# A change to a kernel

A Trainium2 kernel in raw Bass. Each change is traced through the code before it is run; then its result is given, and at the end why.

## The inputs

From the reference program:

~~~python
D_MODEL = 1024
BATCH = 1
SEQ = 1024
DEPTH = 1
DEC_BATCH = 8
DEC_SEQ = 1
PAST_LEN = 8192
PAGE_SIZE = 128
MIX_WIDTH = D_MODEL
A_WIDTH = 3 * MIX_WIDTH // 8
A_HEADS = 4
A_HEAD_DIM = A_WIDTH // A_HEADS
CHUNK = 128
B_WIDTH = 3 * MIX_WIDTH // 8
B_BLOCKS = 8
B_BLOCK_DIM = B_WIDTH // B_BLOCKS
CONV_WIDTH = 4
LRU_C = 8.0
C_WIDTH = MIX_WIDTH - A_WIDTH - B_WIDTH
C_HEADS = 4
C_HEAD_DIM = C_WIDTH // C_HEADS
N_MEM = 256
IN_WIDTH = 3 * A_WIDTH + 2 * B_WIDTH + 2 * C_WIDTH
EPS = 1e-6
kernel_name = "hymba_gmlp_rglru_memxattn_step"
_drawn_inputs = setup_inputs
def setup_inputs(seed: int = 0) -> dict:
    key = jax.random.key(seed)
    ks = jax.random.split(key, 32)
    f32 = jnp.float32
    nrm = lambda k, s, sc: jax.random.normal(k, s, f32) * sc
    a_init = jax.random.uniform(ks[20], (DEPTH, B_WIDTH), f32, 0.9, 0.999)
    return {
        "x_prompt": nrm(ks[0], (BATCH, SEQ, D_MODEL), 1.0),
        "x_sample": nrm(ks[1], (DEC_BATCH, DEC_SEQ, D_MODEL), 1.0),
        "mem_prompt": nrm(ks[2], (BATCH, N_MEM, D_MODEL), 1.0),
        "cache_mem_k": nrm(ks[3], (DEPTH, DEC_BATCH, N_MEM, C_HEADS, C_HEAD_DIM), 1.0),
        "cache_mem_v": nrm(ks[4], (DEPTH, DEC_BATCH, N_MEM, C_HEADS, C_HEAD_DIM), 1.0),
        "state_conv": nrm(ks[5], (DEPTH, DEC_BATCH, CONV_WIDTH - 1, B_WIDTH), 1.0),
        "state_h": nrm(ks[6], (DEPTH, DEC_BATCH, B_WIDTH), 0.5),
        "g_pre": 1.0 + nrm(ks[7], (DEPTH, D_MODEL), 0.02),
        "g_post": 1.0 + nrm(ks[8], (DEPTH, D_MODEL), 0.02),
        "w_in": nrm(ks[9], (DEPTH, D_MODEL, IN_WIDTH), D_MODEL ** -0.5),
        "w_out": nrm(ks[10], (DEPTH, MIX_WIDTH, D_MODEL), MIX_WIDTH ** -0.5),
        "g_v": 1.0 + nrm(ks[11], (DEPTH, A_WIDTH), 0.02),
        "w_s": nrm(ks[12], (DEPTH, A_HEADS, CHUNK, CHUNK), CHUNK ** -0.5),
        "b_s": 1.0 + nrm(ks[13], (DEPTH, A_HEADS, CHUNK), 0.02),
        "w_conv": nrm(ks[14], (DEPTH, CONV_WIDTH, B_WIDTH), CONV_WIDTH ** -0.5),
        "b_conv": nrm(ks[15], (DEPTH, B_WIDTH), 0.01),
        "w_a": nrm(ks[16], (DEPTH, B_BLOCKS, B_BLOCK_DIM, B_BLOCK_DIM), B_BLOCK_DIM ** -0.5),
        "b_a": nrm(ks[17], (DEPTH, B_WIDTH), 0.01),
        "w_x": nrm(ks[18], (DEPTH, B_BLOCKS, B_BLOCK_DIM, B_BLOCK_DIM), B_BLOCK_DIM ** -0.5),
        "b_x": nrm(ks[19], (DEPTH, B_WIDTH), 0.01),
        "lru_lambda": jnp.log(a_init) - jnp.log1p(-a_init),
        "g_mem": 1.0 + nrm(ks[21], (DEPTH, D_MODEL), 0.02),
        "w_mk": nrm(ks[22], (DEPTH, D_MODEL, C_WIDTH), D_MODEL ** -0.5),
        "w_mv": nrm(ks[23], (DEPTH, D_MODEL, C_WIDTH), D_MODEL ** -0.5),
    }
def setup_inputs(seed=0):
    import zlib
    import numpy as np
    out = dict(_drawn_inputs(seed))
    spreads = {}
    factors = {'g_post': 38.735,
     'g_v': 25.641,
     'b_s': 45.084,
     'b_a': 22.797,
     'b_x': 8.0,
     'g_mem': 20.508,
     'cache_mem_k': 3.904,
     'cache_mem_v': 3.118}
    for name, (base, spread) in spreads.items():
        noise = np.random.default_rng([zlib.crc32(name.encode()), seed]).standard_normal(out[name].shape)
        drawn = base * np.exp(spread * noise) if base else spread * noise
        out[name] = __import__('jax').numpy.asarray(drawn.astype(out[name].dtype))
    for name, factor in factors.items():
        out[name] = (out[name] * factor).astype(out[name].dtype)
    return out
~~~

## The kernel

This version passes the check below. Parts that the changes do not touch are left out, as marked.

~~~python
from contextlib import ExitStack
import numpy as np
import concourse.bass as bass
from concourse import mybir
F = mybir.dt.float32
R = mybir.dt.float32r
ALU = mybir.AluOpType
ACT = mybir.ActivationFunctionType
AX = mybir.AxisListType
P = 128
DM = 1024
NT, NS = 1024, 8
TT = NT + NS
KT = DM // P
# ... lines 15 to 18 left out
NROW = 6
F0 = NROW * P
FN = TT - F0
F_BANKS = (2, 5, 6, 7)
# ... lines 23 to 25 left out
NH, HD = 4, 64
AH, AD = 4, 96
AW = AH * AD
LRU_C = 8.0
T_Q, T_GC, T_XB, T_V, T_GA, T_GB, T_U, N_TILES = 0, 2, 4, 7, 10, 13, 16, 19
# ... lines 31 to 33 left out
for _name, _n in (("g_pre", 8), ("g_mem", 8), ("w_conv", 12), ("b_conv", 3), ("b_a", 3), ("b_x", 3),
                  ("lam", 3), ("st_conv", 72), ("st_h", 24), ("b_s", 4), ("g_post", 8)):
    PAR[_name] = _at
    _at += _n
N_PAR = _at
K_ORDER = [6, 7, 3, 4, 0, 1, 2, 5]
# ... lines 40 to 50 stand in the diff
XG = 4
GD, GS = 3 * P, 5 * 32
GW = GD + GS + P
class Tally:
    def __init__(self, eng, sem):
# ... lines 56 to 61 left out
    def link(self, ins):
        self.mark(ins)
        self.wait()
def build(nc, d):
    with ExitStack() as ctx:
# ... lines 67 to 71 left out
        with nc.sbuf_tensor("w_stage", [P, 2, DM], F) as w_stage:
            pass
        w_stage_r, w_hi = sb("w_stage_r", [P, 2, DM], R), sb("w_hi", [P, 2, DM], R)
        with nc.sbuf_tensor("w_lo_f", [P, 2, DM], F) as w_lo_f:
            pass
        w_lo = sb("w_lo", [P, 2, DM], R)
        with nc.sbuf_tensor("rstdB", [P, TT], F) as rstdB:
            pass
        rstdB_r = sb("rstdB_r", [P, TT], R)
        probs = sb("probs", [P, TT])
        with nc.sbuf_tensor("kv", [P, TT], F) as kvf:
# ... lines 83 to 85 left out
        with nc.sbuf_tensor("gate_w", [P, 2, GW], F) as gate_w:
            pass
        gw_lo, gw_hi = sb("gw_lo", [P, 2, GW], R), sb("gw_hi", [P, 2, GW], R)
        rows = sb("rows", [P, AW + 8])
        with nc.sbuf_tensor("wsT", [P, AH, P], F) as wsT:
            pass
        wsT_r = sb("wsT_r", [P, AH, P], R)
        with nc.sbuf_tensor("spread", [P, 2 * DM], F) as spread, nc.sbuf_tensor("cache", [P, 4, 512], F) as cache:
# ... lines 94 to 97 left out
        eps = sb("eps", [P, 1])
        fix = kvf[:, 0:4 * P].rearrange("p (t n) -> p t n", t=2)
        ones = kvf[:, 4 * P:5 * P]
# ... lines 101 to 109 left out
        sy, ry, sl = sb("sy", [P, 4]), sb("ry", [P, 2]), sb("sl", [P, 2])
        sst = sb("sst", [32, 4])
        h_last = sb("h_last", [P, 3, NS + 1])
        ps = ctx.enter_context(nc.psum_tensor("ps", [P, 8, 512], F))
        with nc.sbuf_tensor("mixT", [P, KT, TT], F) as mixT, \
             nc.sbuf_tensor("zT", [P, 11, TT], F) as zT, \
             nc.sbuf_tensor("x_ring", [P, 2, TT], F) as x_ring, \
             nc.sbuf_tensor("probsT", [P, TT], F) as probsT:
            pass
        with nc.sbuf_tensor("mixT_r", [P, KT, TT], R) as mixT_r, nc.sbuf_tensor("zT_r", [P, 11, TT], R) as zT_r:
# ... lines 120 to 136 left out
        z_r, x_r = over("z_r", Z0 + 8 * TT, [P, 3 * TT]), over("x_r", XR0, [P, 2 * TT])
# ... lines 138 to 157 left out
        y_f = mixT[:, :, F0:TT]
        x_f = zf[:, 8 * TT:8 * TT + KT * FN].rearrange("p (k n) -> p k n", k=KT)
        sq_f = probsT[:, 0:3 * FN].rearrange("p (s n) -> p s n", s=3)
        sum_f, rstd_f = kvf[:, 0:FN], kvf[:, 5 * P:5 * P + FN]
        y_out = zf[:, 5 * TT:5 * TT + 2 * DM].rearrange("p (c n) -> p c n", c=2)
        g_post = zf[:, 7 * TT:7 * TT + DM]
# ... lines 164 to 170 left out
        of_low = [t[:, :, :].rearrange("p a b -> p (a b)")[:, 0:n * FN].rearrange("p (k n) -> p k n", k=n)
                  for t, n in ((gw_lo, 5), (gw_hi, 3))]
        wo_hi, wo_lo = x_hi, x_lo
        zw = zf[:, TT:TT + 4 * DM].rearrange("p (c n) -> p c n", c=4)
        zw_r = zT_r[:, :, :].rearrange("p a b -> p (a b)")[:, TT:TT + 4 * DM].rearrange("p (c n) -> p c n", c=4)
# ... lines 176 to 178 left out
        left, right = slice(0, 512), slice(512, DM)
# ... lines 180 to 183 left out
        T_AT = {1: (0, left), 3: (0, right), 2: (2, right), 4: (2, left)}
        def t_hi(t, j):
            if t == 1:
                return halves_of((zT_r[:, 0, 0:DM], rstdB_r[:, 0:DM])[j])
            if t == 2:
                return halves_of(w_stage_r[:, j, :])
            return (wo_hi if t == 3 else wo_lo)[:, 2 * j:2 * j + 2, right]
# ... lines 191 to 206 stand in the diff
        memT_in = [sem(f"memT_in{i}") for i in range(4)]
        wm_in = [sem(f"wm_in{i}") for i in range(4)]
        ktile_in = [sem(f"ktile_in{k}") for k in range(KT)]
        w_in = [sem(f"w_in{i}") for i in range(2)]
        x_in = [sem(f"x_in{i}") for i in range(2)]
# ... lines 212 to 215 left out
        y_stored = [sem(f"y_stored{i}") for i in range(2)]
        kv_stored, conv_stored, side_stored, vs_stored = map(sem, (
            "kv_stored", "conv_stored", "side_stored", "vs_stored"))
        const_set, w_masked, wlo_done, qc_done, xsq_done, whi_done, xhi_done = map(sem, (
            "const_set", "w_masked", "wlo_done", "qc_done", "xsq_done", "whi_done", "xhi_done"))
# ... lines 221 to 230 left out
        z_done, z_used, rstdp_done = map(sem, ("z_done", "z_used", "rstdp_done"))
# ... lines 232 to 237 left out
        gate_done, gate_used, vt_done, vt_used = map(sem, ("gate_done", "gate_used", "vt_done", "vt_used"))
# ... lines 239 to 241 left out
        ysq_half, yg_half, y_last, x_free = map(sem, ("ysq_half", "yg_half", "y_last", "x_free"))
        traw_done, thi_done, tlo_done, sraw_done, fhi_done, flo_done = map(sem, (
            "traw_done", "thi_done", "tlo_done", "sraw_done", "fhi_done", "flo_done"))
        prod_done, snap_done, cadd_done, y5_done = map(sem, ("prod_done", "snap_done", "cadd_done", "y5_done"))
        ofhi_done, oflo_done, f_done, fsq_done, f_out, fsum_done, froot_done, yf_ready, xf_in = map(sem, (
# ... lines 247 to 257 left out
        wohi_done, wo_done, ohi_done, o_done = map(sem, ("wohi_done", "wo_done", "ohi_done", "o_done"))
        firsthi_done, first_done = sem("firsthi_done"), sem("first_done")
        y_done, ysq_done, yms_done, yroot_done, y_used, y_ready = map(sem, (
# ... lines 261 to 264 left out
        def _(sp):
# ... lines 266 to 287 left out
                sp.dma_start(mixT[:, k, :], d["xT"][:, k, :]).then_inc(ktile_in[k], 16)
# ... lines 289 to 362 left out
            sp.dma_start(d["o_h"], h_last[:, :, :]).then_inc(side_stored, 16)
            def load_x(c, u):
                sp.dma_start(x_ring[:, u, 0:DM], d["x_all"][c * P:(c + 1) * P, :]).then_inc(x_in[u], 16)
            sp.wait_ge(b_done, 3)
            load_x(0, 1)
            load_x(1, 0)
            sp.dma_start(g_post, d["g_post"].partition_broadcast(P)).then_inc(tables_in, 16)
            def store_y(c):
                sp.dma_start(d["o_y"][c * P:(c + 1) * P, :], y_of(c)).then_inc(y_stored[1 - c % 2], 16)
            for c in range(NPLAIN):
# ... lines 373 to 385 stand in the diff
                sp.dma_start(d["o_y"][4 * P:5 * P, cols], y_of(4, cols)).then_inc(y_stored[1], 16)
            sp.wait_ge(y_stored[0], 16 * 3)
            sp.wait_ge(y_stored[1], 16 * 4)
            sp.wait_ge(kv_stored, 16)
            sp.wait_ge(conv_stored, 48)
            sp.wait_ge(side_stored, 48)
            sp.wait_ge(vs_stored, 16)
        @block.tensor
        def _(pe):
            def parts(g, slot, k, cols, x, bank):
                wk = slice(k * P, (k + 1) * P)
                for n, (w, xx) in enumerate(((w_hi, x_hi), (w_hi, x_lo), (w_lo, x_hi))):
# ... lines 398 to 400 left out
            def gemm(m, g, slot, between=None):
                if g == 0:
                    pe.wait_ge(wlo_done, m + 1)
                pe.wait_ge(z_used, g + 1 if isinstance(m, int) and m == 2 else m * 3 + (g - 2))
                last_use = isinstance(m, int) and m == N_TILES - 1 and g == NG - 1
# ... lines 406 to 591 left out
            for g in range(NG):
                gemm(15 + (g + 1) // 3, (g + 1) % 3, 1 - (g + 1) // 3)
                for c in range(3 * g, 3 * g + 3):
# ... lines 595 to 597 left out
                    elif c == 2:
# ... lines 599 to 611 left out
            def project(c, u, first=False):
                if not first:
                    pe.wait_ge(o_done, c)
                for x, k in enumerate(K_ORDER):
                    if first:
                        pe.wait_ge(first_done, x // 2 + 1)
# ... lines 618 to 628 stand in the diff
                for part, (o, w) in enumerate(((o_hi, wo_hi), (o_hi, wo_lo), (o_lo, wo_hi))):
                    last = pe.matmul(ps[:, 3 * u + n, :], o[:, u, ok], w[:, k, cols],
                                     start=(x == 0 and part == 0), stop=(x == KT - 1 and part == 2))
                return last
            pe.wait_ge(gate_used, 18)
            project(0, 1, first=True)
            def of_lo(k):
                return of_low[0][:, k, :] if k < 5 else of_low[1][:, k - 5, :]
            def project_features(n):
                bank, rows_n = F_BANKS[n % 4], slice(n * P, (n + 1) * P)
                if n >= 4:
                    pe.wait_ge(fsq_done, n - 3)
                    pe.wait_ge(f_out, n - 3)
                for x, k in enumerate(K_ORDER):
                    for part, (w, o) in enumerate(((wo_hi, of_hi[:, k, :]), (wo_hi, of_lo(k)), (wo_lo, of_hi[:, k, :]))):
# ... lines 644 to 658 stand in the diff
                for k in range(KT // 2):
                    hi, lo = form_hi[f][:, k, :], form_lo[f][:, k, :]
                    for part, (o, w) in enumerate(((hi, w_hi_of(k)), (hi, w_lo_of(k)), (lo, w_hi_of(k)))):
                        last = pe.matmul(ps[:, PROD_BANK[PRODUCT[form]], :], o, w, start=(k == 0 and part == 0),
                                         stop=(k == KT // 2 - 1 and part == 2))
                last.then_inc(prod_done, 1)
            def block_of(t, row, cols):
                return lambda k: t[:, 4 * row + k, cols]
            def t_high(t):
                return lambda k: t_hi(t, k // 2)[:, k % 2, :]
# ... lines 669 to 689 stand in the diff
                    hi, lo = form_hi[f][:, k, :], form_lo[f][:, k, :]
                    high, low = wo_hi[:, 4 + k, cols], wo_lo[:, 4 + k, cols]
                    for part, (o, w) in enumerate(((hi, high), (hi, low), (lo, high))):
                        last = pe.matmul(ps[:, bank, 0:256], o, w, start=(k == 0 and part == 0),
                                         stop=(k == KT // 2 - 1 and part == 2))
                last.then_inc(prod_done, 1)
        @block.scalar
        def _(act):
            own = Tally(act, act_own)
            def split_w(m, slot, arrived):
# ... lines 700 to 702 left out
                act.activation(w_hi[:, slot, :], w_stage[:, slot, :], ACT.Copy).then_inc(whi_done, 1)
# ... lines 704 to 707 left out
            for m in range(2):
                act.activation(w_hi[:, m, 0:WF], w_first[:, m, :], ACT.Copy).then_inc(wfirsthi_done, 1)
            act.wait_ge(par_in, 16)
            def high_x_groups(k):
                for g in range(NG):
                    cols = slice(g * GN, (g + 1) * GN)
                    act.activation(x_hi[:, k, cols], mixT[:, k, cols], ACT.Copy, scale=pc("g_pre", k)).then_inc(xghi_done, 1)
# ... lines 715 to 717 left out
            for k in range(2, KT):
                if k < 4:
                    act.wait_ge(w_in[k - 2], 16)
                    act.activation(w_hi[:, k - 2, WF:DM], w_stage[:, k - 2, WF:DM], ACT.Copy).then_inc(whi_done, 1)
# ... lines 722 to 737 left out
            for i in range(4):
# ... lines 739 to 743 left out
                if i == 1:
# ... lines 745 to 747 left out
                    for g in range(NG):
                        act.wait_ge(rstdp_done, g + 1)
                        act.activation(rstdB[:, g * GN:(g + 1) * GN], ps[:, 5 + g, 0:GN], ACT.Sqrt, scale=1.0 / DM,
                                       bias=eps[:, :]).then_inc(root_done, 1)
# ... lines 752 to 769 left out
            for src in range(2):
                for hh in range(2):
                    r, to = slice(hh * HD, (hh + 1) * HD), (hh + src) % 2
                    act.activation(k_hh[to * HD:(to + 1) * HD, hh, :, :],
                                   ps[r, 5, :].rearrange("p (t n) -> p t n", t=2), ACT.Copy,
                                   scale=-HD ** -0.5).then_inc(khi_done, 1)
# ... lines 776 to 783 left out
            def attention(s, u, after=None):
# ... lines 785 to 797 left out
                for h in range(NH):
                    act.activation(probs[:, h * NM:(h + 1) * NM], probs[:, h * NM:(h + 1) * NM], ACT.Copy,
                                   scale=rsum[:, h:h + 1]).then_inc(pn_done, 1)
# ... lines 801 to 835 left out
            def gate_sigmoids(j, g):
                for gate, (dst, bias) in enumerate(((s_rs[j], "b_a"), (s_is[j], "b_x"))):
                    n = (j * 3 + g) * 2 + gate
                    act.wait_ge(gate_done, n + 1)
                    act.activation(dst[:, g * GN:(g + 1) * GN], ps[:, 3 + n % 3, 0:GN], ACT.Sigmoid,
                                   bias=pc(bias, j)).then_inc(gate_used, 1)
# ... lines 842 to 910 left out
            def first_high_o(i):
                k = FIRST_PARTS[i]
                act.activation(o_hi[:, 1, :].rearrange("p (k n) -> p k n", k=KT)[:, k, :], mixT[:, k, 0:P],
                               ACT.Copy).then_inc(firsthi_done, 1)
            act.wait_ge(z_done, 3 * (N_TILES - 1))
# ... lines 916 to 919 left out
            act.wait_ge(z_used, 3 * (N_TILES - 2) + 1)
            first_high_o(2)
            place(2)
            def split_o(c0, slot):
                act.activation(o_hi[:, slot, :].rearrange("p (k n) -> p k n", k=KT),
                               mixT[:, :, c0:c0 + P], ACT.Copy).then_inc(ohi_done, 1)
            def y_stats(c, u):
                act.wait_ge(y_done, c + 1)
                if c > 0:
                    act.wait_ge(ysq_done, c)
                act.activation(probs[:, 0:DM].rearrange("p (a b) -> p a b", a=2), ps[:, 3 * u:3 * u + 2, :],
                               ACT.Square, accum_out=sy[:, u:u + 1]).then_inc(ysq_done, 1)
                act.wait_ge(ysq_done, c + 1)
                act.activation(ry[:, u:u + 1], sy[:, u:u + 1], ACT.Sqrt, scale=1.0 / DM,
                               bias=eps[:, :]).then_inc(yroot_done, 1)
            for n, k in enumerate(K_ORDER):
# ... lines 936 to 938 left out
                else:
                    act.wait_ge(z_done, 3 * N_TILES)
                act.activation(wo_hi[:, k, 0:DM], wo_source(n), ACT.Copy).then_inc(wohi_done, 1)
                if n == 3:
                    act.wait_ge(b_done, 3)
                    act.wait_ge(z_used, 3 * (N_TILES - 1) + 1)
                    first_high_o(3)
            split_o(P, 0)
            act.wait_ge(z_used, 3 * N_TILES)
# ... lines 948 to 958 stand in the diff
                if n >= 3:
                    act.wait_ge(fsum_done, max(1, n - 3))
                act.activation(sq_f[:, n % 3, :], part, ACT.Square).then_inc(fsq_done, 1)
                act.activation(y_f[:, n, :], part, ACT.Copy, scale=pc("g_post", n)).then_inc(f_out, 1)
            def t_highs(t, j, made):
# ... lines 964 to 1037 stand in the diff
            def low_w(m, slot):
                pool.wait_ge(whi_done, m + 1)
                pool.tensor_tensor(w_lo[:, slot, :], w_stage[:, slot, :], w_hi[:, slot, :].bitcast(F),
                                   ALU.subtract).then_inc(wlo_done, 1)
            pool.memset(ones[:, :], 1.0).then_inc(const_set, 1)
            pool.memset(ident[:, :], 0.0).then_inc(const_set, 1)
            pool.wait_ge(const_set, 2)
            pool.affine_select(out=ident[:, :], in_=ident[:, :], compare_op=ALU.not_equal, fill=1.0, base=0,
                               pattern=[[-1, P]], channel_multiplier=1).then_inc(const_set, 1)
            pool.wait_ge(const_set, 3)
            for mt in range(MT):
                z = v_z[mt][:, :, :].rearrange("p (t o) n -> p o t n", t=2)
                for odd in range(2):
                    pool.tensor_scalar(z[:, 1, :, 2 * HD:3 * HD] if odd else z[:, 0, :, 0:HD],
                                       ones[:, :].rearrange("p (t n) -> p t n", t=2), 0.0, None,
                                       ALU.mult).then_inc(const_set, 1)
            pool.memset(eps[:, :], EPS).then_inc(const_set, 1)
            pool.memset(ones_r.bitcast(F), 1.0).then_inc(const_set, 1)
            pool.wait_ge(wlo_done, 2)
            low_w(2, 0)
            for i in range(4):
                kk = slice(2 * i, 2 * i + 2)
                pool.wait_ge(mhi_done, 2 * i + 2)
                pool.tensor_tensor(w_mem_lo[:, kk, :], w_mem[:, kk, :], w_mem_hi[:, kk, :].bitcast(F),
                                   ALU.subtract).then_inc(wmlo_done, 1)
# ... lines 1063 to 1074 left out
            for s in range(NCH):
# ... lines 1076 to 1082 left out
                for hh in range(2):
                    r, to = slice(hh * HD, (hh + 1) * HD), slice((1 - hh) * HD, (2 - hh) * HD)
# ... lines 1085 to 1151 left out
        def _(dve):
            own = Tally(dve, dve_own)
# ... lines 1154 to 1296 left out
            def convolve(j):
# ... lines 1298 to 1304 left out
                def first():
# ... lines 1306 to 1509 left out
            def finish(c, u, stored):
                dve.wait_ge(yroot_done, c + 1)
                own.link(dve.reciprocal(ry[:, u:u + 1], ry[:, u:u + 1]))
                if stored is not None:
                    dve.wait_ge(y_stored[u], stored)
                dve.scalar_tensor_tensor(y_out[:, u, :].rearrange("p (a b) -> p a b", a=2), ps[:, 3 * u:3 * u + 2, :],
                                         ry[:, u:u + 1], g_post.rearrange("p (a b) -> p a b", a=2),
                                         ALU.mult, ALU.mult).then_inc(y_used, 1)
            def add_squares(n):
                dve.wait_ge(fsq_done, n + 1)
                if n > 1:
                    dve.wait_ge(fsum_done, n - 1)
                dve.tensor_tensor(sum_f, sq_f[:, 0, :] if n == 1 else sum_f, sq_f[:, n % 3, :],
                                  ALU.add).then_inc(fsum_done, 1)
            def t_raw(t, j, after=None):
                if after is not None:
                    dve.wait_ge(traw_done, after)
                to = wo_raw[T_AT[t][0] + j][:, :, T_AT[t][1]]
                a, b = {1: (wo_raw[j][:, :, right], wo_raw[j][:, :, left]),
                        3: (wo_raw[2 + j][:, :, right], wo_raw[j][:, :, right]),
                        2: (wo_raw[2 + j][:, :, right], wo_raw[j][:, :, left]),
                        4: (wo_raw[2 + j][:, :, left], wo_raw[2 + j][:, :, right])}[t]
                dve.tensor_tensor(to, a, b, ALU.subtract).then_inc(traw_done, 1)
            def t_lows(t, j, highs):
                at, cols = T_AT[t]
# ... lines 1535 to 1546 stand in the diff
                dve.wait_ge(prod_done, n + 1)
                if added is not None:
                    dve.wait_ge(cadd_done, added)
                dve.tensor_tensor(to, blocks(ps[:, PROD_BANK[n], :]), other, ALU.add).then_inc(cadd_done, 1)
            dve.wait_ge(wohi_done, KT)
            dve.wait_ge(wo_done, KT)
            for t in (1, 3):
                for j in range(2):
                    t_raw(t, j)
# ... lines 1556 to 1631 stand in the diff
            scale_part(1)
# ... lines 1633 to 1639 stand in the diff
_OUTS = {"o_y": [F0, DM], "o_yT": [P, KT, FN], "o_kv": [P, MT, 512], "o_conv": [P, 3, 3 + NS], "o_st": [P, 72],
         "o_h": [P, 3, 1 + NS], "o_vs": [NS, AW]}
def kernel(**inputs):
    import concourse.bacc as bacc
    from concourse.bass_utils import run_bass_kernel_spmd
# ... lines 1645 to 1653 left out
    cols = np.concatenate([w_in[:, cuts[n]:cuts[n] + P * t] for n, t in order], axis=1)
    w_tiles = cols.reshape(KT, P, N_TILES, P).transpose(2, 1, 0, 3).reshape(N_TILES, P, DM)
# ... lines 1656 to 1679 left out
        "xT": tiles(x_all.T),
# ... lines 1681 to 1712 left out
~~~

## The check

Each version is built for the chip and then run in the instruction-level simulator with its race detector on. The run must end, and the outputs must be finite and agree with the reference within bounds. A version can fail by a data race, a semaphore race, a deadlock, NaN or inf, wrong values, a read of memory that it has not written, or a refusal by the build. The simulator fills memory that was never written with NaN and refuses most reads of bytes that still belong to an earlier tile.

## Change 1, to the kernel above

~~~diff
--- before.py
+++ after.py
@@ -40,11 +40,13 @@
 FIRST_PARTS = (slice(6, 8), slice(3, 5), slice(0, 2), slice(2, 6, 3))
 MIX_BANKS = (6, 7, 4)
 SPATIAL_BANKS = (6, 7, 4, 5, 3, 4, 6, 7)
-NPLAIN = 4
+NPLAIN = 2
 NPROD = 7
-FORM = {"a22": 0, "a12": 1, "s1": 2, "a11": 3, "s2": 4, "s3": 5, "s4": 6}
-PRODUCT = {"a11": 0, "s2": 1, "s1": 2, "s3": 3, "a22": 4, "s4": 5, "a12": 6}
-PROD_BANK = (5, 6, 7, 3, 4, 2, 0)
+FORM = {"a11": 0, "s2": 1, "s1": 2, "s3": 3, "a22": 4, "s4": 5, "a12": 6,
+        "a22b": 7, "a12b": 8, "a11b": 9, "s1b": 10, "s2b": 11, "s3b": 12, "s4b": 13}
+PRODUCT = {form: n for n, form in enumerate(("a11", "s2", "s1", "s3", "a22", "s4", "a12",
+                                             "a11b", "s2b", "s1b", "s3b", "a22b", "s4b", "a12b"))}
+PROD_BANK = (5, 6, 7, 3, 4, 2, 0) * 2
 LAST_BANKS = (0, 1)
 NPAIR = NCH // 2
 WARM = 11
@@ -191,16 +193,22 @@
         def blocks(t):
             return t.rearrange("p (k n) -> p k n", k=KT // 2)
         gw_flat = gw_lo[:, :, :].rearrange("p a b -> p (a b)")
-        form_hi = [blocks(gw_flat[:, 0:512]), blocks(gw_hi[:, :, :].rearrange("p a b -> p (a b)")[:, 0:512]), mixT_r[:, 0:4, 0:P],
-                   blocks(w_hi[:, 1, left]), blocks(w_hi[:, 1, right]), mixT_r[:, 0:4, P:2 * P],
-                   blocks(gw_hi[:, :, :].rearrange("p a b -> p (a b)")[:, 3 * FN:3 * FN + 512])]
-        form_lo = [blocks(gw_flat[:, 512:1024]), wsT_r[:, :, :], mixT_r[:, 4:8, 0:P],
-                   blocks(w_lo[:, 1, left]), blocks(w_lo[:, 1, right]), mixT_r[:, 4:8, P:2 * P], blocks(z_r[:, KT * FN:KT * FN + 512])]
+        gw_hi_flat = gw_hi[:, :, :].rearrange("p a b -> p (a b)")
+        form_hi = [blocks(w_hi[:, 1, left]), blocks(w_hi[:, 1, right]), mixT_r[:, 0:4, 0:P], mixT_r[:, 0:4, P:2 * P],
+                   blocks(w_hi[:, 0, left]), blocks(gw_hi_flat[:, 3 * FN:3 * FN + 512]), blocks(w_hi[:, 0, right])]
+        form_lo = [blocks(w_lo[:, 1, left]), blocks(w_lo[:, 1, right]), mixT_r[:, 4:8, 0:P], mixT_r[:, 4:8, P:2 * P],
+                   blocks(w_lo[:, 0, left]), blocks(z_r[:, KT * FN:KT * FN + 512]), blocks(w_lo[:, 0, right])]
+        form_hi += [blocks(gw_flat[:, 0:512]), blocks(gw_hi_flat[:, 0:512])] + [form_hi[FORM[f]] for f in ("a11", "s1", "s2", "s3", "s4")]
+        form_lo += [blocks(gw_flat[:, 512:1024]), wsT_r[:, :, :]] + [form_lo[FORM[f]] for f in ("a11", "s1", "s2", "s3", "s4")]
         s_raw = {"s2": blocks(w_lo_f[:, 1, right]), "s1": mixT[:, 4:8, 0:P], "s3": mixT[:, 4:8, P:2 * P],
                  "s4": blocks(zf[:, 8 * TT + KT * FN:8 * TT + KT * FN + 512])}
+        RAW_ORDER = ("s3", "s1", "s2", "s4", "s1b", "s3b", "s2b", "s4b")
+        def block_rows(form):
+            a, c = {"a11": (0, 2), "a12": (4, 2), "a22": (4, 3), "a11b": (0, 4), "a12b": (4, 4), "a22b": (4, 5)}[form]
+            return mixT[:, a:a + 4, c * P:(c + 1) * P]
         u1, u2, u3, u4 = (mixT[:, 4 * a:4 * a + 4, b * P:(b + 1) * P] for b in (2, 3) for a in range(2))
         def y_of(c, cols=slice(0, DM)):
-            return probs[:, cols] if c == 4 else y_out[:, 1 if c == 5 else 1 - c % 2, cols]
+            return probs[:, cols] if c == 4 else y_out[:, (1, 0, 0, 1, 0, 1)[c], cols]
         def pc(name, i=0, n=1):
             return par[:, PAR[name] + i:PAR[name] + i + n]
         par_in, tables_in, memn_in = map(sem, ("par_in", "tables_in", "memn_in"))
@@ -373,13 +381,15 @@
                 sp.wait_ge(y_ready, c + 1)
                 store_y(c)
                 load_x(c + 2, 1 - c % 2)
-                if c == 1:
-                    sp.wait_ge(f_done, KT)
-                    sp.dma_start(x_f, d["xT"][:, :, F0:TT]).then_inc(xf_in, 16)
-                if c == 2:
-                    sp.wait_ge(yf_ready, 1)
-                    sp.dma_start(d["o_yT"], y_f).then_inc(side_stored, 16)
-            sp.wait_ge(y5_done, 2)
+            sp.wait_ge(f_done, KT)
+            sp.dma_start(x_f, d["xT"][:, :, F0:TT]).then_inc(xf_in, 16)
+            for n, c in enumerate((3, 2)):
+                sp.wait_ge(y5_done, 2 * n + 2)
+                store_y(c)
+                load_x(c + 2, 1 - c % 2)
+            sp.wait_ge(yf_ready, 1)
+            sp.dma_start(d["o_yT"], y_f).then_inc(side_stored, 16)
+            sp.wait_ge(y5_done, 6)
             store_y(5)
             for n, cols in enumerate((right, left)):
                 sp.wait_ge(y_last, n + 1)
@@ -618,11 +628,6 @@
                         pe.wait_ge(wo_done, x + 1)
                     for n in range(2):
                         last = product(u, k, n, x)
-                    if c == 2 and x == 3:
-                        pe.wait_ge(const_set, 10)
-                        pe.wait_ge(fsum_done, KT - 1)
-                        pe.wait_ge(f_out, KT)
-                        pe.matmul(ps[:, F_BANKS[0], 0:FN], ones[:, :], sum_f, start=True, stop=True).then_inc(f_done, 1)
                 last.then_inc(y_done, 1)
             def product(u, k, n, x):
                 ok, cols = slice(k * P, (k + 1) * P), slice(n * 512, (n + 1) * 512)
@@ -644,15 +649,11 @@
                         last = pe.matmul(ps[:, bank, 0:FN], w[:, k, rows_n], o,
                                          start=(x == 0 and part == 0), stop=(x == KT - 1 and part == 2))
                 last.then_inc(f_done, 1)
-            for c in range(1, NPLAIN):
-                if c > 1:
-                    pe.wait_ge(y_used, c - 1)
-                project(c, (c + 1) % 2)
-                if c == 1:
-                    pe.wait_ge(z_used, 3 * N_TILES)
-                    pe.wait_ge(oflo_done, 2)
-                    for n in range(KT):
-                        project_features(n)
+            project(1, 0)
+            pe.wait_ge(z_used, 3 * N_TILES)
+            pe.wait_ge(oflo_done, 2)
+            for n in range(KT):
+                project_features(n)
             def pair_product(form, w_hi_of, w_lo_of):
                 f = FORM[form]
                 pe.wait_ge(flo_done, f + 1)
@@ -669,21 +670,38 @@
             def t_low(t):
                 at, cols = T_AT[t]
                 return lambda k: t_lo[at + k // 2][:, k % 2, cols]
+            pe.wait_ge(f_out, 6)
             pair_product("a11", block_of(wo_hi, 0, left), block_of(wo_lo, 0, left))
             pe.wait_ge(tlo_done, 2)
+            pe.wait_ge(f_out, KT)
             pair_product("s2", t_high(2), t_low(2))
+            pe.wait_ge(const_set, 10)
+            pe.wait_ge(fsum_done, KT - 1)
+            pe.matmul(ps[:, F_BANKS[0], 0:FN], ones[:, :], sum_f, start=True, stop=True).then_inc(f_done, 1)
             pe.wait_ge(tlo_done, 4)
             pair_product("s1", t_high(1), t_low(1))
-            pe.wait_ge(y_used, 3)
+            pe.wait_ge(y_used, 1)
             pe.wait_ge(tlo_done, 6)
             pair_product("s3", t_high(3), t_low(3))
             pe.wait_ge(tlo_done, 8)
             pair_product("a22", t_high(4), t_low(4))
             pe.wait_ge(froot_done, 1)
             pair_product("s4", block_of(wo_hi, 1, right), block_of(wo_lo, 1, right))
-            pe.wait_ge(y_used, 4)
-            pe.wait_ge(flo_done, NPROD)
-            f = FORM["a12"]
+            pe.wait_ge(y_used, 2)
+            pair_product("a12", block_of(wo_hi, 1, left), block_of(wo_lo, 1, left))
+            pe.wait_ge(snap_done, 1)
+            pair_product("a11b", block_of(wo_hi, 0, left), block_of(wo_lo, 0, left))
+            pe.wait_ge(cadd_done, 1)
+            pair_product("s2b", t_high(2), t_low(2))
+            pe.wait_ge(cadd_done, 4)
+            pair_product("s1b", t_high(1), t_low(1))
+            pair_product("s3b", t_high(3), t_low(3))
+            pe.wait_ge(cadd_done, 5)
+            pair_product("a22b", t_high(4), t_low(4))
+            pe.wait_ge(cadd_done, 6)
+            pair_product("s4b", block_of(wo_hi, 1, right), block_of(wo_lo, 1, right))
+            pe.wait_ge(cadd_done, 7)
+            f = FORM["a12b"]
             for n, bank in enumerate(LAST_BANKS):
                 cols = slice(256 * n, 256 * n + 256)
                 for k in range(KT // 2):
@@ -948,11 +966,6 @@
             act.wait_ge(cs_done, 1)
             act.activation(of_hi, mixT[:, :, F0:TT], ACT.Copy).then_inc(ofhi_done, 1)
             y_stats(0, 1)
-            def next_split(c):
-                act.wait_ge(y_done, c)
-                if c > 1:
-                    act.wait_ge(o_done, c - 1)
-                split_o((c + 1) * P, c % 2)
             def features_out(n):
                 part = ps[:, F_BANKS[n % 4], 0:FN]
                 act.wait_ge(f_done, n + 1)
@@ -964,74 +977,95 @@
                 at, cols = T_AT[t]
                 act.wait_ge(traw_done, made)
                 act.activation(t_hi(t, j), wo_raw[at + j][:, :, cols], ACT.Copy).then_inc(thi_done, 1)
-            def form_high(form):
-                source = {"a11": mixT[:, 0:4, 4 * P:5 * P], "a12": mixT[:, 4:8, 4 * P:5 * P],
-                          "a22": mixT[:, 4:8, 5 * P:6 * P]}.get(form)
-                if source is None:
-                    source = s_raw[form]
-                    act.wait_ge(sraw_done, {"s3": 1, "s1": 2, "s2": 3, "s4": 4}[form])
+            def form_high(form, freed=None):
+                if freed is not None:
+                    act.wait_ge(prod_done, freed)
+                if form in RAW_ORDER:
+                    source = s_raw[form[:2]]
+                    act.wait_ge(sraw_done, RAW_ORDER.index(form) + 1)
+                else:
+                    source = block_rows(form)
                 act.activation(form_hi[FORM[form]], source, ACT.Copy).then_inc(fhi_done, 1)
             def part_square(source, width, to):
                 act.activation(probsT[:, 0:width], source, ACT.Square, accum_out=to).then_inc(ysq_half, 1)
-            next_split(1)
+            form_high("a11")
             y_stats(1, 0)
-            next_split(2)
             features_out(0)
             act.wait_ge(wlo_done, N_TILES)
             t_highs(2, 0, 5)
             t_highs(2, 1, 6)
+            form_high("s2")
+            form_high("s1")
             features_out(1)
             act.wait_ge(scan_done, 6)
             act.wait_ge(gar_done, 3)
+            form_high("s3")
             t_highs(1, 0, 8)
             features_out(2)
             t_highs(1, 1, 8)
+            form_high("a22")
+            act.wait_ge(gate_done, 18)
+            form_high("s4")
+            form_high("a12")
             for n in range(3, KT):
                 features_out(n)
-            act.wait_ge(gate_done, 18)
-            form_high("a22")
-            form_high("a12")
-            form_high("s1")
+            t_highs(3, 0, 8)
+            t_highs(3, 1, 8)
+            act.wait_ge(prod_done, 1)
+            act.activation(u1, blocks(ps[:, PROD_BANK[0], :]), ACT.Copy).then_inc(snap_done, 1)
+            t_highs(4, 0, 8)
+            t_highs(4, 1, 8)
+            form_high("a22b")
+            form_high("a12b")
             act.wait_ge(f_done, KT + 1)
             act.activation(rstd_f, ps[:, F_BANKS[0], 0:FN], ACT.Sqrt, scale=1.0 / DM,
                            bias=eps[:, :]).then_inc(froot_done, 1)
-            act.wait_ge(y_done, 3)
-            form_high("a11")
-            y_stats(2, 1)
-            form_high("s2")
-            form_high("s3")
-            form_high("s4")
-            y_stats(3, 0)
-            t_highs(3, 0, 8)
-            t_highs(3, 1, 8)
-            act.wait_ge(prod_done, 1)
-            act.wait_ge(o_done, 3)
+            form_high("a11b", PRODUCT["a11"] + 1)
+            form_high("s1b", PRODUCT["s1"] + 1)
+            form_high("s2b")
+            def pair_stats(c, first, added):
+                parts = sl[:, :] if c == 3 else sy[:, 2:4]
+                act.wait_ge(cadd_done, added)
+                part_square(y_of(c, right), 512, parts[:, 0:1])
+                act.wait_ge(ysq_half, first + 1)
+                act.activation(parts[:, 0:1], parts[:, 0:1], ACT.Identity, scale=1.0 / DM, bias=eps[:, :]).then_inc(yms_done, 1)
+                act.wait_ge(cadd_done, added + 1)
+                part_square(y_of(c, left), 512, parts[:, 1:2])
+                act.wait_ge(ysq_half, first + 2)
+                act.wait_ge(yms_done, first // 2 + 1)
+                act.wait_ge(y_used, 2)
+                act.activation(ry[:, 1 - c % 2:2 - c % 2], parts[:, 1:2], ACT.Sqrt, scale=1.0 / DM,
+                               bias=parts[:, 0:1]).then_inc(yroot_done, 1)
+            act.wait_ge(fsum_done, KT - 1)
+            pair_stats(3, 0, 4)
+            form_high("s3b")
+            form_high("s4b")
+            pair_stats(2, 2, 6)
+            act.wait_ge(prod_done, NPROD + 1)
+            act.wait_ge(y5_done, 4)
             act.activation(u1, blocks(ps[:, PROD_BANK[0], :]), ACT.Copy).then_inc(snap_done, 1)
-            t_highs(4, 0, 8)
-            t_highs(4, 1, 8)
-            act.wait_ge(fsum_done, KT - 1)
-            act.wait_ge(cadd_done, 4)
+            act.wait_ge(cadd_done, 11)
             part_square(y_of(5, right), 512, sl5[:, 0:1])
-            act.wait_ge(ysq_half, 1)
+            act.wait_ge(ysq_half, 5)
             act.activation(sl5[:, 0:1], sl5[:, 0:1], ACT.Identity, scale=1.0 / DM, bias=eps[:, :]).then_inc(yms_done, 1)
-            act.wait_ge(cadd_done, 5)
+            act.wait_ge(cadd_done, 12)
             part_square(y_of(5, left), 512, sl5[:, 1:2])
-            act.wait_ge(ysq_half, 2)
-            act.wait_ge(yms_done, 1)
+            act.wait_ge(ysq_half, 6)
+            act.wait_ge(yms_done, 3)
             act.activation(ry[:, 0:1], sl5[:, 1:2], ACT.Sqrt, scale=1.0 / DM, bias=sl5[:, 0:1]).then_inc(yroot_done, 1)
-            act.wait_ge(cadd_done, 6)
+            act.wait_ge(cadd_done, 13)
             part_square(y_of(4, right), 512, sl4[:, 0:1])
-            act.wait_ge(ysq_half, 3)
+            act.wait_ge(ysq_half, 7)
             act.activation(sl4[:, 0:1], sl4[:, 0:1], ACT.Identity, scale=1.0 / DM, bias=eps[:, :]).then_inc(yms_done, 1)
-            act.wait_ge(cadd_done, 7)
+            act.wait_ge(cadd_done, 14)
             part_square(y_of(4, slice(0, 256)), 256, sl4[:, 1:2])
-            act.wait_ge(ysq_half, 4)
-            act.wait_ge(yms_done, 2)
+            act.wait_ge(ysq_half, 8)
+            act.wait_ge(yms_done, 4)
             act.activation(sl4[:, 1:2], sl4[:, 1:2], ACT.Identity, scale=1.0 / DM, bias=sl4[:, 0:1]).then_inc(yms_done, 1)
-            act.wait_ge(cadd_done, 8)
+            act.wait_ge(cadd_done, 15)
             part_square(y_of(4, slice(256, 512)), 256, sl4[:, 2:3])
-            act.wait_ge(ysq_half, 5)
-            act.wait_ge(yms_done, 3)
+            act.wait_ge(ysq_half, 9)
+            act.wait_ge(yms_done, 5)
             act.activation(ry[:, 1:2], sl4[:, 2:3], ACT.Sqrt, scale=1.0 / DM, bias=sl4[:, 1:2]).then_inc(yroot_done, 1)
         @block.gpsimd
         def _(pool):
@@ -1535,12 +1569,19 @@
                 dve.wait_ge(thi_done, highs)
                 dve.tensor_tensor(t_lo[at + j][:, :, cols], wo_raw[at + j][:, :, cols], t_hi(t, j).bitcast(F),
                                   ALU.subtract).then_inc(tlo_done, 1)
-            a11, a12 = mixT[:, 0:4, 4 * P:5 * P], mixT[:, 4:8, 4 * P:5 * P]
-            a21, a22 = mixT[:, 0:4, 5 * P:6 * P], mixT[:, 4:8, 5 * P:6 * P]
-            def form_raw(form, a, b, op):
-                dve.tensor_tensor(s_raw[form], a, b, op).then_inc(sraw_done, 1)
-            def form_low(form, source):
+            def form_raw(form, c, freed=None):
+                if freed is not None:
+                    dve.wait_ge(prod_done, freed)
+                a11, a12 = mixT[:, 0:4, c * P:(c + 1) * P], mixT[:, 4:8, c * P:(c + 1) * P]
+                a21, a22 = mixT[:, 0:4, (c + 1) * P:(c + 2) * P], mixT[:, 4:8, (c + 1) * P:(c + 2) * P]
+                a, b, op = {"s3": (a11, a21, ALU.subtract), "s1": (a21, a22, ALU.add),
+                            "s2": (a22, s_raw["s3"], ALU.subtract), "s4": (a12, s_raw["s2"], ALU.subtract)}[form[:2]]
+                if form[:2] in ("s2", "s4"):
+                    dve.wait_ge(sraw_done, RAW_ORDER.index(form))
+                dve.tensor_tensor(s_raw[form[:2]], a, b, op).then_inc(sraw_done, 1)
+            def form_low(form):
                 f = FORM[form]
+                source = s_raw[form[:2]] if form in RAW_ORDER else block_rows(form)
                 dve.wait_ge(fhi_done, f + 1)
                 dve.tensor_tensor(form_lo[f], source, form_hi[f].bitcast(F), ALU.subtract).then_inc(flo_done, 1)
             def add_to(to, n, other, added=None):
@@ -1556,76 +1597,106 @@
             finish(0, 1, None)
             for j in range(2):
                 t_raw(2, j, 1 + j)
+            dve.wait_ge(first_done, 4)
+            dve.wait_ge(o_done, 1)
+            form_raw("s3", 2)
+            form_raw("s1", 2)
+            dve.wait_ge(y_done, 1)
+            form_raw("s2", 2)
+            dve.wait_ge(gate_done, 18)
+            form_raw("s4", 2)
             finish(1, 0, None)
             for j in range(2):
                 t_raw(4, j, 5 + j)
-            for n in range(1, KT):
-                add_squares(n)
-                if n < 3:
-                    t_lows(2, n - 1, n)
-                elif n < 5:
-                    t_lows(1, n - 3, n)
-            dve.wait_ge(first_done, 4)
-            dve.wait_ge(o_done, 1)
-            form_raw("s3", a11, a21, ALU.subtract)
-            form_raw("s1", a21, a22, ALU.add)
-            form_low("a22", a22)
-            form_low("a12", a12)
-            form_low("s1", s_raw["s1"])
+            form_low("a11")
+            for n, form in enumerate(("s2", "s1", "s3", "a22", "s4", "a12", None)):
+                add_squares(n + 1)
+                if n < 4:
+                    t_lows((2, 1)[n // 2], n % 2, n + 1)
+                if form is not None:
+                    form_low(form)
+            for j in range(2):
+                t_lows(3, j, 5 + j)
+            for j in range(2):
+                t_lows(4, j, 7 + j)
+            dve.wait_ge(snap_done, 1)
+            dve.wait_ge(flo_done, NPROD)
+            add_to(u2, 1, u1)
+            form_low("a22b")
+            form_low("a12b")
+            form_low("a11b")
+            add_to(u4, 2, u2, 1)
+            form_raw("s1b", 4, PRODUCT["s1"] + 1)
             dve.wait_ge(froot_done, 1)
             own.link(dve.reciprocal(rstd_f, rstd_f))
             dve.wait_ge(f_out, KT)
             own.link(dve.tensor_tensor(y_f, y_f, rstd_f.unsqueeze(1).broadcast_to([P, KT, FN]), ALU.mult))
+            add_to(u3, 3, u2, 1)
+            dve.wait_ge(y_stored[1], 16)
+            add_to(blocks(y_of(3, right)), 2, u3, 3)
+            form_raw("s3b", 4, PRODUCT["s3"] + 1)
+            form_raw("s2b", 4, PRODUCT["s2"] + 1)
+            add_to(blocks(y_of(3, left)), 4, u3, 3)
+            form_low("s1b")
+            def scale_half(c, cols, to, added):
+                dve.wait_ge(cadd_done, added)
+                dve.tensor_tensor(to, blocks(y_of(c, cols)), blocks(g_post[:, cols]), ALU.mult).then_inc(yg_half, 1)
+            def close_rows(c, u, halves, root, scaled_halves):
+                dve.wait_ge(yroot_done, root)
+                own.link(dve.reciprocal(ry[:, u:u + 1], ry[:, u:u + 1]))
+                dve.wait_ge(x_in[u], 16 * 2)
+                dve.wait_ge(yg_half, scaled_halves)
+                for cols, scaled in halves:
+                    dve.scalar_tensor_tensor(blocks(y_of(c, cols)), scaled, ry[:, u:u + 1], blocks(x_ring[:, u, cols]),
+                                             ALU.mult, ALU.add).then_inc(y5_done, 1)
+            scale_half(3, right, u2, 4)
+            form_raw("s4b", 4, PRODUCT["s4"] + 1)
+            form_low("s2b")
+            scale_half(3, left, u3, 5)
+            close_rows(3, 0, ((right, u2), (left, u3)), 3, 2)
+            dve.wait_ge(y_stored[0], 16)
+            add_to(blocks(y_of(2, right)), 5, u4, 2)
+            form_low("s3b")
+            add_to(blocks(y_of(2, left)), 6, u1)
+            scale_half(2, right, u4, 6)
+            scale_half(2, left, u1, 7)
+            form_low("s4b")
+            close_rows(2, 1, ((right, u4), (left, u1)), 4, 4)
+            dve.wait_ge(snap_done, 2)
+            dve.wait_ge(y5_done, 4)
+            add_to(u2, 8, u1)
+            add_to(u4, 9, u2, 8)
             dve.wait_ge(xf_in, 16)
             dve.tensor_tensor(y_f, y_f, x_f, ALU.add).then_inc(yf_ready, 1)
-            dve.wait_ge(y_done, 3)
-            form_low("a11", a11)
-            dve.wait_ge(sraw_done, 1)
-            form_raw("s2", a22, s_raw["s3"], ALU.subtract)
-            finish(2, 1, 16)
-            dve.wait_ge(gate_done, 18)
-            dve.wait_ge(sraw_done, 3)
-            form_raw("s4", a12, s_raw["s2"], ALU.subtract)
-            form_low("s2", s_raw["s2"])
-            form_low("s3", s_raw["s3"])
-            form_low("s4", s_raw["s4"])
-            finish(3, 0, 16)
-            for j in range(2):
-                t_lows(3, j, 5 + j)
-            dve.wait_ge(snap_done, 1)
-            add_to(u2, 1, u1)
-            for j in range(2):
-                t_lows(4, j, 7 + j)
-            add_to(u4, 2, u2, 1)
-            add_to(u3, 3, u2, 1)
-            dve.wait_ge(y_stored[1], 32)
-            add_to(blocks(y_of(5, right)), 2, u3, 3)
-            dve.wait_ge(cadd_done, 4)
+            add_to(u3, 10, u2, 8)
+            dve.wait_ge(y_stored[0], 32)
+            add_to(blocks(y_of(5, right)), 9, u3, 10)
+            dve.wait_ge(cadd_done, 11)
             dve.tensor_tensor(u2, blocks(y_of(5, right)), blocks(g_post[:, right]), ALU.mult).then_inc(yg_half, 1)
-            add_to(blocks(y_of(5, left)), 4, u3, 3)
-            dve.wait_ge(cadd_done, 5)
+            add_to(blocks(y_of(5, left)), 11, u3, 10)
+            dve.wait_ge(cadd_done, 12)
             dve.tensor_tensor(u3, blocks(y_of(5, left)), blocks(g_post[:, left]), ALU.mult).then_inc(yg_half, 1)
             dve.wait_ge(yroot_done, 5)
             own.link(dve.reciprocal(ry[:, 0:1], ry[:, 0:1]))
             dve.wait_ge(x_in[0], 16 * 3)
-            dve.wait_ge(yg_half, 2)
+            dve.wait_ge(yg_half, 6)
             for cols, scaled in ((right, u2), (left, u3)):
                 dve.scalar_tensor_tensor(blocks(y_of(5, cols)), scaled, ry[:, 0:1], blocks(x_ring[:, 0, cols]),
                                          ALU.mult, ALU.add).then_inc(y5_done, 1)
-            add_to(blocks(y_of(4, right)), 5, u4, 2)
+            add_to(blocks(y_of(4, right)), 12, u4, 9)
             def last_part(n):
                 cols = slice(256 * n, 256 * n + 256)
-                dve.wait_ge(prod_done, NPROD + n)
+                dve.wait_ge(prod_done, 2 * NPROD + n)
                 dve.tensor_tensor(y_of(4, cols).rearrange("p (k n) -> p k n", k=2),
                                   ps[:, LAST_BANKS[n], 0:256].rearrange("p (k n) -> p k n", k=2),
                                   u1[:, 2 * n:2 * n + 2, :], ALU.add).then_inc(cadd_done, 1)
             def scale_part(n):
                 cols = slice(256 * n, 256 * n + 256)
-                dve.wait_ge(cadd_done, 7 + n)
+                dve.wait_ge(cadd_done, 14 + n)
                 dve.tensor_tensor(u1[:, 2 * n:2 * n + 2, :], y_of(4, cols).rearrange("p (k n) -> p k n", k=2),
                                   g_post[:, cols].rearrange("p (k n) -> p k n", k=2), ALU.mult).then_inc(yg_half, 1)
             last_part(0)
-            dve.wait_ge(cadd_done, 6)
+            dve.wait_ge(cadd_done, 13)
             dve.tensor_tensor(u4, blocks(y_of(4, right)), blocks(g_post[:, right]), ALU.mult).then_inc(yg_half, 1)
             scale_part(0)
             last_part(1)
@@ -1633,7 +1704,7 @@
             dve.wait_ge(yroot_done, 6)
             own.link(dve.reciprocal(ry[:, 1:2], ry[:, 1:2]))
             dve.wait_ge(x_in[1], 16 * 3)
-            dve.wait_ge(yg_half, 5)
+            dve.wait_ge(yg_half, 9)
             for cols, scaled in ((right, u4), (left, u1)):
                 dve.scalar_tensor_tensor(blocks(y_of(4, cols)), scaled, ry[:, 1:2], blocks(x_ring[:, 1, cols]),
                                          ALU.mult, ALU.add).then_inc(y_last, 1)
~~~

### Trace

1. Hunks in order.
- NPLAIN goes from 4 to 2. FORM and PRODUCT get 14 entries, and PROD_BANK is the seven banks twice.
- `form_hi` and `form_lo` are relocated to `w_hi`, `w_lo`, `gw_hi`, `gw_lo`, `mixT_r`, `z_r`, `wsT_r`. RAW_ORDER and `block_rows` are new, and `y_of` slots become (1,0,0,1,0,1).
- SP stores rows 0, 1, 3, 2, 5, 4 with `y_stored[1 - c % 2]`. The `x_f` load and `o_yT` store move.
- PE drops two plain projections, moves the `sum_f` matmul and runs two rounds of seven products.
- ACT drops `next_split`, reorders `form_high` and adds `pair_stats`.
- DVE gets new `form_raw` and `form_low`, plus `scale_half`, `close_rows` and renumbered counts.

2. Do form indices match issue order? ACT issues a11, s2, s1, s3, a22, s4, a12, a22b, a12b, a11b, s1b, s2b, s3b, s4b, so `fhi_done` runs 1 to 14 in FORM order. DVE `form_low` runs in the same order. `form_raw` runs s3, s1, s2, s4, s1b, s3b, s2b, s4b, which is RAW_ORDER. PE order equals PRODUCT. All counts agree.

3. Are form buffers free on first use?
- a11 writes `w_hi[:, 1, left]` after ACT's `act.wait_ge(z_used, 3 * N_TILES)`, so the gemms are finished.
- `s_raw["s2"]` in `w_lo_f` follows `dve.wait_ge(y_done, 1)`, which PE reaches after its gemms.
- s3 and s1 overwrite `mixT` columns 0 to 256 after `first_done` 4 and `o_done` 1.
- s4 and a12 follow `gate_done` 18. s4's high part starts at 3*264 = 792 of `gw_hi` and ends at 1304, inside 1344 and past the three `of_low` tiles there.
- a22b and a12b cover `of_low` bytes. ACT has passed `prod_done` 1 by then, and PE issues that product after every feature product.

4. Second-round reuse: a11b waits `prod_done` 1. s1b raw waits 3, s3b raw 4, s2b raw 2, s4b raw 6. ACT reaches the s2b, s3b and s4b highs through `sraw_done` 7, 6 and 8, which follow those waits. Does s2b read a spoiled s3? `form_raw("s2b", ...)` precedes `form_low("s3b")` on DVE, and s4b raw precedes `form_low("s2b")`. The operands are intact.

5. u1 to u4 are the four blocks of chunks 2 and 3. ACT's snap into u1 follows `prod_done` 1, hence `flo_done` 1, and ACT has itself waited for the raws. DVE writes u2 after `dve.wait_ge(flo_done, NPROD)`. The second snap waits `y5_done` 4, the last read of u1 by `close_rows(2, ...)`.

6. PSUM, first round.
- a11 takes bank 5 after `f_out` 6; features 1 and 5 used it.
- s2 takes bank 6 after `f_out` 8. Only the Copy's count is waited for, not `fsq_done`; the Square is the earlier read in ACT's strict FIFO, so it has ended too.
- s1 takes bank 7 after `fsum_done` 7. s3 takes bank 3 after `y_used` 1, s4 bank 2 after `froot_done`, and a12 bank 0 after `y_used` 2.

Second round: bank 5 waits `snap_done` 1, bank 6 `cadd_done` 1, bank 7 `cadd_done` 4 (its second reader), bank 4 5, bank 2 6 and bank 0 7. Bank 3's reader is count 3, already covered.

7. Does a cycle exist? s2b needs `flo_done` 12. DVE gets there after add 5, which needs `prod_done` 5, all first round. ACT's `f_done` 9 comes from PE right after s2. `t_lows(4, ...)` needs `thi_done` 8, which ACT issues after the snap on `prod_done` 1. `close_rows(3, ...)` needs `yroot_done` 3 from `pair_stats(3, 0, 4)`, which needs `cadd_done` 5. `form_low("s4b")` needs `fhi_done` 14, issued before `pair_stats(2, ...)`. No loop appears. `t_highs(3, ...)` overwrites `wo_hi` right only after `f_done` 8, when projections and features are past it.

8. Counts: `cadd_done` is 4, 5 for row 3, 6, 7 for row 2, 11, 12 for row 5, and 13 to 15 for row 4. `yg_half` reaches 2, 4, 6, 9; `ysq_half` 2, 4, 6, 9; `yms_done` 1, 2, 3, 5. Each wait matches. Pool's loop over plain rows and the definitions of `sl5` and `sl4` are left out.

9. Output stores: slot against semaphore.
- Row 0 leaves `y_out[1]` on `y_stored[1]`, to 16.
- Row 1 leaves `y_out[0]` on `y_stored[0]`, to 16.
- Row 3 leaves `y_out[1]` on `y_stored[1 - 3 % 2]`, which is `y_stored[0]`, to 32.
- Row 2 leaves `y_out[0]` on `y_stored[1]`, to 32.
- Row 5 brings `y_stored[0]` to 48, and row 4 brings `y_stored[1]` to 64.

The final waits 16*3 and 16*4 hold.

10. Can `dve.wait_ge(y_stored[1], 16)` before row 3 be met by the wrong store? Row 2's store needs `y5_done` 4, which is later on DVE. Only row 0 can raise it.

11. Can `dve.wait_ge(y_stored[0], 16)` before row 2 be met by the wrong store? It must prove that row 1's store has finished reading `y_out[0]`. It stands after `close_rows(3, ...)`, whose two increments take `y5_done` to 2 and release SP's `store_y(3)` on the same semaphore. SP has no wait for row 1's store in between: it waits `f_done` and `y5_done`. DVE's earlier store wait was on `y_stored[1]`. So both stores can be in flight when DVE waits for 16. The Trainium skill's DMA page says a DMA's 16 comes from engines finishing independently, that completion is not FIFO per issuing engine, and that two DMAs in flight sharing a semaphore can satisfy a wait before the earlier one has landed. The threshold can thus be met by a mix of rows 1 and 3, and `add_to(blocks(y_of(2, right)), ...)` could write `y_out[0]` under row 1's store. In the old order, `finish(3, 0, 16)` passed this wait before row 3's store could issue; the change loses that order.

12. Remaining: `y_stored[0]` at 32 before row 5 needs both stores complete, and row 5's store is later. `x_in[0]` and `x_in[1]` are each consumed at 32 before the third load issues. `xf_in` has one increment.

13. Weighing: arithmetic, buffers, banks and progress hold on the printed lines. The one fault is the shared `y_stored[0]` at threshold 16, an unordered increment on every schedule even if row 1's store usually ends long before. A checker of semaphore order should report it; the overwritten bytes are the lesser, timing-dependent consequence. A semaphore race is the forecast.

Verdict before the run: it fails with a semaphore race (chance of passing: 27 in 100).

### Result

The version passed the check. It also gave the right result on a Trainium2 chip.

## Why change 1 passed

A near version read memory that it had not written, or went out of bounds:

~~~text
RuntimeError: Attempt to read data for sbuf tensor w_lo_f (id: 11) accessed memory that's potentially conflicting with
  - w_lo (line 70, 
~~~

From that version to this one:

~~~diff
--- before.py
+++ after.py
@@ -1639,5 +1639,4 @@
             add_to(blocks(y_of(3, left)), 4, u3, 3)
             form_low("s1b")
-            form_low("s2b")
             def scale_half(c, cols, to, added):
                 dve.wait_ge(cadd_done, added)
@@ -1652,9 +1651,10 @@
                                              ALU.mult, ALU.add).then_inc(y5_done, 1)
             scale_half(3, right, u2, 4)
+            form_raw("s4b", 4, PRODUCT["s4"] + 1)
+            form_low("s2b")
             scale_half(3, left, u3, 5)
             close_rows(3, 0, ((right, u2), (left, u3)), 3, 2)
             dve.wait_ge(y_stored[0], 16)
             add_to(blocks(y_of(2, right)), 5, u4, 2)
-            form_raw("s4b", 4, PRODUCT["s4"] + 1)
             form_low("s3b")
             add_to(blocks(y_of(2, left)), 6, u1)
~~~

The tightest place is the second-round s2 operand. `s_raw["s2"]` is `w_lo_f[:, 1, right]`, and the declarations free `w_lo_f` just before `w_lo` is made. `form_lo` for s2 is `w_lo[:, 1, right]`, shared by `"s2b"`. So `form_low("s2b")` subtracts in place: it overwrites its raw sum with the low part, under the other tensor's name.

`form_raw("s4b", ...)` still needs that sum, in `(a12, s_raw["s2"], ALU.subtract)`. No semaphore repairs the wrong order. Here `form_raw("s4b", 4, PRODUCT["s4"] + 1)` stands directly before `form_low("s2b")` in DVE's stream, so the sum is read first. The raw's `prod_done` threshold of 6 needs only first-round products, so the earlier place makes no cycle.

The near version issued `form_low("s2b")` after `form_low("s1b")`, and `form_raw("s4b", ...)` only after row 2's first `add_to`. The message names a read of `w_lo_f` conflicting with `w_lo`. It names no instruction, but the two hunks move only this pair. The rule is the check's refusal of bytes owned by another tensor; the overlap is from the code and the message. Round one is safe because all four raws precede every low part.

The trace in hindsight. Step 11 went wrong at "So both stores can be in flight when DVE waits for 16", and step 13 carried it as "an unordered increment on every schedule". Step 11 is right that the printed SP code has no wait on row 1's store before `store_y(3)`, and that the DMA page warns about shared semaphores. It overlooked a DVE wait that orders the two stores, so its claims that the change loses the old order and that `add_to` could write under row 1's store are false too.

`close_rows(3, 0, ...)` first passes `dve.wait_ge(x_in[u], 16 * 2)`. The second load on `x_in[0]` is `load_x(3, 0)`, which SP issues right after row 1's store on the same queue. Both move 128 partitions, so by the DMA page each uses all 16 engines, and an engine's semaphore increment lands only after every earlier write from that engine. `x_in[0]` at 32 therefore shows that row 1's store is complete, its 16 on `y_stored[0]` included, before `y5_done` 2 can release row 3's store. The threshold of 16 is not ambiguous here, which agrees with the clean simulator run and the right result on the chip.

Step 4 did close the real risk, with "s4b raw precedes `form_low("s2b")`", but without saying that the two buffers share bytes.

To carry over. When a split into high and low parts is repeated over aliased scratch, check that every raw sum derived from an operand is issued before the low part that overwrites it in place. A reused store semaphore deserves a note, but weigh whether its two DMAs can really be in flight together before ranking it first.
